# A change to a kernel

A Trainium2 kernel in Tile. Each change is traced through the code before it is run; then its result is given, and at the end why.

## The inputs

From the reference program:

~~~python
D_MODEL = 1024
BATCH = 1
SEQ = 1024
DEPTH = 1
N_M = 4
HD_M = 128
MW = N_M * HD_M
MLSTM_CHUNK = 128
CONV_W = 5
N_A = 4
HD_A = 64
AW = N_A * 2 * HD_A
D_MIX = MW + AW
Q_BLOCK = 128
REL_BUCKETS = 32
REL_MAX_DIST = 128
D_FF = 4 * D_MODEL
EPS = 1e-6
C_QK_M = 0
C_V_M = 2 * MW
C_O_M = 3 * MW
C_G = 4 * MW
C_Q_A = C_G + 4 * N_M
C_K_A = C_Q_A + AW
C_V_A = C_K_A + AW
D_IN = C_V_A + AW
kernel_name = 'hybrid_mlstm_diffattn_block'
_drawn_inputs = setup_inputs
def setup_inputs(seed: int = 0) -> dict:
    key = jax.random.key(seed)
    ks = jax.random.split(key, 20)
    f32 = jnp.float32
    nrm = lambda k, s, sc: jax.random.normal(k, s, f32) * sc
    forget_base = jnp.array([0.0, 1.0, 0.0, 1.0], f32)[:, None] * jnp.linspace(3.0, 6.0, N_M, dtype=f32)[None, :]
    return {
        'x': nrm(ks[0], (BATCH, SEQ, D_MODEL), 1.0),
        'norm1_g': 1.0 + nrm(ks[1], (DEPTH, D_MODEL), 0.02),
        'w_in': nrm(ks[2], (DEPTH, D_MODEL, D_IN), D_MODEL ** -0.5),
        'conv_w': nrm(ks[3], (DEPTH, CONV_W, 2 * MW), CONV_W ** -0.5),
        'conv_b': nrm(ks[4], (DEPTH, 2 * MW), 0.01),
        'gate_b': forget_base[None] + nrm(ks[5], (DEPTH, 4, N_M), 0.1),
        'mlstm_norm_g': 1.0 + nrm(ks[6], (DEPTH, MW), 0.02),
        'q_norm_g': 1.0 + nrm(ks[7], (DEPTH, HD_A), 0.02),
        'k_norm_g': 1.0 + nrm(ks[8], (DEPTH, HD_A), 0.02),
        'lambdas': nrm(ks[9], (DEPTH, 4, HD_A), 0.1),
        'diff_norm_g': 1.0 + nrm(ks[10], (DEPTH, AW), 0.02),
        'rel_bias': nrm(ks[11], (REL_BUCKETS, N_A), 0.5),
        'w_out': nrm(ks[12], (DEPTH, D_MIX, D_MODEL), D_MIX ** -0.5),
        'norm2_g': 1.0 + nrm(ks[13], (DEPTH, D_MODEL), 0.02),
        'w_ff1': nrm(ks[14], (DEPTH, D_MODEL, D_FF), D_MODEL ** -0.5),
        'w_ff2': nrm(ks[15], (DEPTH, D_FF, D_MODEL), D_FF ** -0.5),
    }
def setup_inputs(seed=0):
    import zlib
    import numpy as np
    out = dict(_drawn_inputs(seed))
    spreads = {}
    factors = {'conv_b': 8.0,
     'mlstm_norm_g': 7.942,
     'q_norm_g': 5.437,
     'k_norm_g': 5.831,
     'lambdas': 5.165,
     'diff_norm_g': 5.466,
     'norm2_g': 3.322}
    for name, (base, spread) in spreads.items():
        noise = np.random.default_rng([zlib.crc32(name.encode()), seed]).standard_normal(out[name].shape)
        drawn = base * np.exp(spread * noise) if base else spread * noise
        out[name] = __import__('jax').numpy.asarray(drawn.astype(out[name].dtype))
    for name, factor in factors.items():
        out[name] = (out[name] * factor).astype(out[name].dtype)
    return out
~~~

## The kernel

This version passes the check below. Parts that the changes do not touch are left out, as marked.

~~~python
import math
from contextlib import ExitStack, nullcontext
import concourse.bass as bass
import concourse.tile as tile
from concourse import mybir
from concourse._compat import with_exitstack
from concourse.masks import make_identity
F32 = mybir.dt.float32
F32R = mybir.dt.float32r
AF = mybir.ActivationFunctionType
ALU = mybir.AluOpType
PSUM = bass.MemoryType.PSUM
P = 128
S = 1024
D = 1024
KT = D // P
NC = S // P
NH = 4
HB = 512
EPS = 1e-6
# ... lines 21 to 26 stand in the diff
V_CB = 48
V_MG = 56
V_DG = 60
V_G2 = 64
V_QG = 72
V_KG = 73
V_GI = 74
V_GF = 75
# ... lines 35 to 37 left out
def hybrid_block_kernel(ctx: ExitStack, tc: tile.TileContext, xT, w_v, w_kg, w_c, w_va, w_qa, w_o, w_1, w_2, vec, rel, onehot, outT):
    nc = tc.nc
    const = ctx.enter_context(tc.tile_pool(reuse_waits="tile", name="const", bufs=1))
    m_dram = tc.dram_tile([64, P], F32, name="m_dram")
    sc_dram = tc.dram_tile([64, P], F32, name="sc_dram")
    dec_dram = tc.dram_tile([64, 1], F32, name="dec_dram")
    bt_dram = tc.dram_tile([NH, 2048], F32, name="bt_dram")
    vm_dram = tc.dram_tile([NC, P, 512], F32, name="vm_dram")
    va_dram = tc.dram_tile([NC, P, 512], F32, name="va_dram")
# ... lines 47 to 52 stand in the diff
    ones = const.tile([P, P], F32, name="ones")
    nc.gpsimd.memset(ones, 1.0)
    vecs = const.tile([P, V_N], F32, name="vecs")
    nc.sync.dma_start(vecs[:, 0:V_CW], vec[:, 0:V_CW])
    def vcol(i, n=1):
        return vecs[:, i : i + n]
    cst = const.tile([P, 32], F32, name="cst")
    lnk = cst[:, 0:1]
    nc.gpsimd.memset(lnk, 0.5 * math.log(P))
    one11 = ones[0:1, 0:1]
# ... lines 63 to 69 stand in the diff
        nc.vector.tensor_scalar(dg, vcol(V_DG, 4), math.sqrt(P) * (1.0 - LAM_INIT), None, op0=ALU.mult)
        nc.vector.tensor_scalar(g2, vcol(V_G2, 8), math.sqrt(D), None, op0=ALU.mult)
        nc.vector.tensor_scalar(nqk, vcol(V_QG), vcol(V_KG), -8.0, op0=ALU.mult, op1=ALU.mult)
        for i in range(2):
            l = vcol(V_LM + 128 * i, 64)
            nc.vector.tensor_tensor_reduce(
                l, l, vcol(V_LM + 128 * i + 64, 64), 1.0, 0.0, ALU.mult, ALU.add, lms[:, i : i + 1]
            )
        nc.scalar.activation(lms, lms, AF.Exp)
        nc.vector.tensor_tensor(nlam, lms[:, 1:2], lms[:, 0:1], op=ALU.subtract)
        nc.vector.tensor_scalar(nlam, nlam, -LAM_INIT, None, op0=ALU.add)
# ... lines 81 to 84 left out
    actx = ExitStack()
    apool = actx.enter_context(tc.tile_pool(reuse_waits="tile", name="apool", bufs=1))
    hhi = [apool.tile([P, S], F32R, name=f"hhi{k}") for k in range(KT)]
    hlo = [apool.tile([P, S], F32R, name=f"hlo{k}") for k in range(KT)]
    rb = apool.tile([P, S], F32, name="rb")
    rcol = apool.tile([P, NC], F32, name="rcol")
    def split_tiles(pool, tag, bufs, raw_pool, raw_bufs, lo_eng, name, width=1024):
        raw = raw_pool.tile([P, width], F32, tag="raw", name=f"raw_{name}", bufs=raw_bufs)
        hi = pool.tile([P, width], F32R, tag=f"{tag}h", name=f"hi_{name}", bufs=bufs)
        lo = pool.tile([P, width], F32R, tag=f"{tag}l", name=f"lo_{name}", bufs=bufs)
        def load(src, at, n):
            sl = slice(at, at + n)
            nc.sync.dma_start(raw[:, sl], src[:, sl])
            with issued():
                nc.scalar.activation(hi[:, sl], raw[:, sl], AF.Copy)
            lo_eng.tensor_tensor(lo[:, sl], raw[:, sl], hi[:, sl].bitcast(F32), op=ALU.subtract)
        return hi, lo, load
    def split(pool, src, tag, raw_pool, bufs, raw_bufs, lo_eng, name):
        hi, lo, load = split_tiles(pool, tag, bufs, raw_pool, raw_bufs, lo_eng, name)
        load(src, 0, 1024)
        return hi, lo
    latest = [None]
    copied, earlier = [None], []
    def act(*args, **kw):
        copied[0] = nc.scalar.activation(*args, **kw).ins
    def issued():
        i = earlier[-4] if len(earlier) >= 4 else None
        return tc.issue_after(i) if i is not None else nullcontext()
    loaded = [None]
    def mm3(out, ahi, alo, bhi, blo, start, stop):
        nc.tensor.matmul(out, ahi, bhi, start=start, stop=False)
        nc.tensor.matmul(out, ahi, blo, start=False, stop=False)
        latest[0] = nc.tensor.matmul(out, alo, bhi, start=False, stop=stop).ins
    w2ctx, wctx = ExitStack(), ExitStack()
    wpools = [(w2ctx.enter_context(tc.tile_pool(reuse_waits="tile", name="wpool2", bufs=1)), 2)]
    wpools.append((wctx.enter_context(tc.tile_pool(reuse_waits="tile", name="wpool3", bufs=1)), 3))
    wturn = [0]
    def wstage(name, lo_eng):
        pool, bufs = wpools[0 if len(wpools) == 1 or wturn[0] % 5 < 2 else 1]
        wturn[0] += 1
        return split_tiles(pool, "w", bufs, wpools[0][0], 2, lo_eng, name, 1056)
    def wsplit(src, name, lo_eng=None, n=1024):
        hi, lo, load = wstage(name, lo_eng or nc.gpsimd)
        load(src, 0, n)
        return hi[:, 0:n], lo[:, 0:n]
    gctx = ExitStack()
    gp = gctx.enter_context(tc.tile_pool(reuse_waits="tile", name="gates", bufs=1, side="right"))
    kgctx = ExitStack()
    kgp = kgctx.enter_context(tc.tile_pool(reuse_waits="tile", name="kgp", bufs=1, side="right"))
    sctx = ExitStack()
    stp = sctx.enter_context(tc.tile_pool(reuse_waits="tile", name="start", bufs=2, side="right"))
    with tc.tile_pool(reuse_waits="tile", name="ps0", bufs=8, space=PSUM) as ps0:
        acc = stp.tile([P, S], F32, name="acc", bufs=1)
        pv = [ps0.tile([P, HB], F32, tag="pv", name=f"pv{t}") for t in range(NC)]
        for _ in range(12):
            nc.tensor.matmul(pv[0][:, 0:P], ones, ones, start=True, stop=True)
        for k in range(KT):
            parts = (4, 2)[k] if k < 2 else 1
            n = S // parts
# ... lines 144 to 146 left out
            for i in range(parts):
                sl = slice(i * n, (i + 1) * n)
                if k == 0 and i == 0:
                    wload(w_v[0], 0, HB)
                elif k > 1 and k % 2 == 0:
                    wload(w_v[k // 2], 0, 1024)
                load = nc.sync.dma_start(xt[:, sl], xT[k][:, sl])
                if k == 0 and i == parts - 1:
                    wload(w_v[0], HB, HB)
                nc.scalar.activation(hhi[k][:, sl], xt[:, sl], AF.Copy, scale=vcol(V_G1 + k))
                nc.vector.scalar_tensor_tensor(
                    hlo[k][:, sl], xt[:, sl], vcol(V_G1 + k), hhi[k][:, sl].bitcast(F32), op0=ALU.mult, op1=ALU.subtract
                )
            if k == 0:
                nc.gpsimd.tensor_tensor(acc, xt, xt, op=ALU.mult)
            else:
                sq = stp.tile([P, S], F32, tag="sq", name=f"sq{k}")
                if k < 2:
                    nc.gpsimd.tensor_tensor(sq, xt, xt, op=ALU.mult)
                else:
                    nc.scalar.activation(sq, xt, AF.Square)
                nc.gpsimd.tensor_tensor(acc, acc, sq, op=ALU.add)
            o = (k % 2) * HB
            ops = [(hhi[k], whi), (hlo[k], whi), (hhi[k], wlo)]
            order = [(t, i) for i in range(3) for t in range(NC)] if k == 0 else [(t, i) for t in range(NC) for i in range(3)]
            for t, i in order:
                a, b = ops[i]
                nc.tensor.matmul(
                    pv[t], a[:, t * P : (t + 1) * P], b[:, o : o + HB], start=k == 0 and i == 0, stop=k == KT - 1 and i == 2
# ... lines 176 to 182 left out
        for t in range(NC):
            if t % 2 == 0:
                nc.scalar.activation(vr[t], pv[t], AF.Copy)
            else:
                nc.vector.tensor_copy(vr[t], pv[t])
    mctx = ExitStack()
    psM = mctx.enter_context(tc.tile_pool(reuse_waits="tile", name="psM", bufs=2, space=PSUM))
    psctxA = ExitStack()
    psA = psctxA.enter_context(tc.tile_pool(reuse_waits="tile", name="psA", bufs=2, space=PSUM))
    pending = []
    rate = [1, 1]
    def step():
# ... lines 195 to 197 left out
        with tc.issue_after(latest[0]):
            while n > 0 and pending:
                try:
                    next(pending[0])
# ... lines 202 to 207 left out
    def proj(src, name):
        earlier.append(copied[0])
        whi, wlo = wsplit(src, name)
        p = psA.tile([P, S], F32, tag="pj", name=f"pj_{name}")
        for half in range(2):
            sl = slice(half * HB, (half + 1) * HB)
            for k in range(KT):
                kk = slice(k * P, (k + 1) * P)
                mm3(p[:, sl], whi[:, kk], wlo[:, kk], hhi[k][:, sl], hlo[k][:, sl], k == 0, k == KT - 1)
# ... lines 217 to 219 left out
    def head_norm(pool, src, z, t, name):
        zt = z
# ... lines 222 to 236 left out
    def head_turn(pool, tag, bufs, z, g, is_q):
        dst = q_dram if is_q else k_dram
# ... lines 239 to 241 left out
        for h in range(NH):
# ... lines 243 to 246 left out
            if is_q:
                pr = p.rearrange("p (b t) -> p b t", t=P)[:, :, ::-1]
                zv = zz.rearrange("p i (b t) -> p i b t", t=P)
# ... lines 250 to 264 left out
    def distance_bias():
# ... lines 266 to 272 left out
        for i in range(4):
            sl = slice(i * HB, (i + 1) * HB)
# ... lines 275 to 283 left out
    def first_norms():
        pc = psM.tile([P, HB], F32, tag="sA", name="prc")
# ... lines 286 to 297 left out
    zs = [kgp.tile([P, 4, HB], F32, tag="z", name=f"z{i}", bufs=2) for i in range(2)]
    pkg = {}
    for t in range(NC):
        if t < NC - 1:
# ... lines 302 to 304 left out
            for n, (k, a, j) in enumerate((k, a, j) for k in range(KT) for a in ts for j in range(2)):
                tt = slice(a * P, (a + 1) * P)
                hi, lo = wkg[k // 2]
# ... lines 308 to 339 left out
        nc.scalar.activation(w, w, AF.Exp, scale=-1.0)
# ... lines 341 to 366 left out
        for (rows, _), at in zip(dirs, (P - 1, 0)):
# ... lines 368 to 405 left out
        for (rows, _), at in zip(dirs, (P - 1, 0)):
# ... lines 407 to 417 left out
        for i, (src, dst) in enumerate(((u, ucol), (ws, wcol), (fl, fcol))):
# ... lines 419 to 421 left out
    def row_block(src, name, lo_eng, done):
        w = [wsplit(src[i], f"{name}{i}", lo_eng) for i in range(4)]
        for tp in range(NC // 2):
            p = psA.tile([P, S], F32, tag="pj", name=f"p{name}{tp}")
            last = tp == NC // 2 - 1
            order = [(j, k) for k in range(KT) for j in range(2)] if last else [(j, k) for j in range(2) for k in range(KT)]
# ... lines 428 to 442 left out
    zs.append(kgp.tile([P, 4, HB], F32, tag="z", name="z2", bufs=2))
# ... lines 444 to 454 left out
    mpool = mpctx.enter_context(tc.tile_pool(reuse_waits="tile", name="mpool", bufs=1, side="right"))
# ... lines 456 to 471 left out
    def mlstm(h, q, k):
# ... lines 473 to 476 left out
        idx = lambda d, c: d * 32 + h * 8 + c
        kts = []
        for g in range(2):
# ... lines 480 to 483 left out
            kt = mpool.tile([P, HB], F32, tag="kt", name=f"kt{h}{g}", bufs=2)
# ... lines 485 to 517 left out
        for g in range(2):
# ... lines 519 to 538 left out
            for i in range(4):
                sl = slice((4 * g + i) * P, (4 * g + i + 1) * P)
# ... lines 541 to 550 left out
        for g in range(2):
            e, qs = es[g]
            to = mpool.tile([P, 4, 2, 129], F32, tag="to", name=f"to{h}{g}", bufs=2)
            for i in range(4):
                c = 4 * g + i
                sl = slice(i * P, (i + 1) * P)
# ... lines 557 to 580 left out
            nc.gpsimd.tensor_tensor(hf, hf, nd[:, 12:16][:, :, None].to_broadcast([P, 4, P]), op=ALU.mult)
            tos.append(to)
            yield
        turns.append(mlstm_turn(h, tos))
    def mlstm_turn(h, tos):
        for g in range(2):
# ... lines 587 to 590 left out
            mf = mpool.tile([P, HB], F32, tag="kt", name=f"mf{h}{g}", bufs=2)
            act(mf, po, AF.Copy, scale=mg[:, h : h + 1])
# ... lines 593 to 595 left out
    for h in range(NH):
        q = conv(h, "q")
        k = conv(4 + h, "k")
        pending.append(mlstm(h, q, k))
    def va_done(t, p):
        vt = z1[:, t % 4]
        nc.scalar.activation(vt, p, AF.Copy, scale=rcol[:, t : t + 1])
# ... lines 603 to 605 left out
    pending.append(turns.pop())
    drain()
    mpctx.close()
    gctx.close()
    psctxA.close()
    mctx.close()
    wctx.close()
    wpools.pop()
    bctx = ExitStack()
    tpool = bctx.enter_context(tc.tile_pool(reuse_waits="tile", name="tpool", bufs=1, side="right"))
    mix = [[None] * KT for _ in range(2)]
    mix[0][NH:] = [tpool.tile([P, 2, HB], F32R, name=f"mix0{NH + h}") for h in range(NH)]
    spctx = ExitStack()
    spool = spctx.enter_context(tc.tile_pool(reuse_waits="tile", name="spool", bufs=1))
    psctx = ExitStack()
    psB = psctx.enter_context(tc.tile_pool(reuse_waits="tile", name="psB", bufs=1, space=PSUM))
    for tag, bufs in (("pl", 2), ("pav", 1), ("pw", 1)):
        psB.tile([P, S if tag == "pl" else HB], F32, tag=tag, name=f"{tag}_first", bufs=bufs)
    def output_gates():
        for h in range(NH):
            whi, wlo = wsplit(w_c[8 + h], f"o{h}", nc.vector if h < 2 else nc.gpsimd)
            for g in range(2):
                sl = slice(g * HB, (g + 1) * HB)
                p = psB.tile([P, HB], F32, tag="pw", name=f"po{h}{g}")
                for k in range(KT):
                    kt = slice(k * P, (k + 1) * P)
                    mm3(p, whi[:, kt], wlo[:, kt], hhi[k][:, sl], hlo[k][:, sl], k == 0, k == KT - 1)
# ... lines 633 to 637 left out
                nc.vector.tensor_tensor(so, p, rb[:, sl], op=ALU.mult)
                nc.scalar.activation(so, so, AF.Tanh, scale=0.5)
                nc.vector.scalar_tensor_tensor(so, so, 1.0, mf, op0=ALU.add, op1=ALU.mult)
                mm = spool.tile([P, 2, HB], F32R, tag="mm", name=f"mm{h}{g}")
                nc.scalar.activation(mm[:, 0], so, AF.Copy)
                nc.gpsimd.tensor_tensor(mm[:, 1], so, mm[:, 0].bitcast(F32), op=ALU.subtract)
# ... lines 644 to 648 left out
    for half in range(2):
        for h in range(NH):
            head = Item()
            for qi in range(4):
                it = Item()
                it.h, it.half, it.qi, it.qb, it.head = h, half, qi, 4 * half + qi, head
                items.append(it)
    def att_load(it):
        h, half, hd = it.h, it.half, it.head
# ... lines 658 to 666 left out
        first = h * 2048 + 128 * (4 - 4 * half)
        nc.sync.dma_start(hd.toe, bass.AP(tensor=bt_dram.tensor, offset=bt_dram.offset + first, ap=[[1, P], [1, NTOE]]))
        hd.v = tpool.tile([P, NC, P], F32, tag="v", name=f"v{half}{h}", bufs=2)
        nc.sync.dma_start(hd.v, va_dram[:, :, h * P : (h + 1) * P].rearrange("c p v -> p c v"))
    def att_logits(it):
# ... lines 672 to 674 left out
        for m in range(2):
            pl = psB.tile([P, S], F32, tag="pl", name=f"pl{qb}{h}{m}", bufs=2)
            for i in range(2):
                for kh in range(2):
                    sl = slice(kh * HB, (kh + 1) * HB)
                    nc.tensor.matmul(
                        pl[:, sl], hd.q[:, m, i, qi * P : (qi + 1) * P], hd.kk[:, m, sl], start=i == 0, stop=i == 1
# ... lines 682 to 684 left out
            nc.vector.tensor_tensor_reduce(
                lt, pl, hd.toe[:, off : off + S], 1.0, 3.0e38, ALU.add, ALU.min, sm[:, m : m + 1]
            )
            nc.scalar.activation(lt, lt, AF.Exp, bias=sm[:, m : m + 1], scale=-1.0, accum_out=sm[:, 2 + m : 3 + m])
            it.l.append(lt)
    def att_values(it):
        h, qb, sm = it.h, it.qb, it.sm
        s0, s1, rc = sm[:, 2:3], sm[:, 3:4], sm[:, 4:5]
        nc.vector.reciprocal(rc, s1)
        nc.vector.tensor_scalar(rc, rc, s0, nlam, op0=ALU.mult, op1=ALU.mult)
        a = it.l[0]
        nc.vector.scalar_tensor_tensor(a, it.l[1], rc, a, op0=ALU.mult, op1=ALU.add)
        ats = []
        for j2 in range(2):
            pa = psB.tile([P, HB], F32, tag="pa", name=f"pa{qb}{h}{j2}", bufs=2)
            for j in range(4):
                nc.tensor.transpose(pa[:, j * P : (j + 1) * P], a[:, (4 * j2 + j) * P : (4 * j2 + j + 1) * P], ident)
            at = tpool.tile([P, HB], F32, tag="at", name=f"at{qb}{h}{j2}", bufs=2)
            if j2 == 0:
                nc.vector.tensor_copy(at, pa)
            else:
                nc.scalar.activation(at, pa, AF.Copy)
            ats.append(at)
        pav = psB.tile([P, HB], F32, tag="pav", name=f"pav{qb}{h}")
        for c in range(NC):
            at = ats[c // 4][:, (c % 4) * P : (c % 4 + 1) * P]
            nc.tensor.matmul(pav[:, 0:P], at, it.head.v[:, c], start=c == 0, stop=c == NC - 1)
        it.on = tpool.tile([P, P], F32, tag="on", name=f"on{qb}{h}", bufs=6)
        nc.scalar.activation(it.on, pav[:, 0:P], AF.Square, accum_out=sm[:, 5:6])
        nc.gpsimd.tensor_scalar(sm[:, 6:7], s0, s0, P * EPS, op0=ALU.mult, op1=ALU.mult)
        nc.gpsimd.tensor_tensor(sm[:, 7:8], sm[:, 5:6], sm[:, 6:7], op=ALU.add)
        rsqrt(sm[:, 7:8], sm[:, 7:8], 1)
        nc.vector.tensor_scalar(it.on, pav[:, 0:P], sm[:, 7:8], None, op0=ALU.mult)
    def att_turn(items):
        h, half = items[0].h, items[0].half
        po = psB.tile([P, HB], F32, tag="pav", name=f"pt{half}{h}")
        for it in items:
            nc.tensor.transpose(po[:, it.qi * P : (it.qi + 1) * P], it.on, ident)
        pr = po.rearrange("p (b t) -> p b t", t=P)[:, :, ::-1]
        mv = mix[half][NH + h].rearrange("p i (b t) -> p i b t", t=P)
        nc.scalar.activation(mv[:, 0], pr, AF.Copy, scale=dg[:, h : h + 1])
# ... lines 726 to 733 stand in the diff
            nc.gpsimd.dma_start(mix[half][h], mx_dram[h][half])
    r2, acc = {}, {}
    def out_product(half, psum):
        sl = slice(half * HB, (half + 1) * HB)
        acc[half] = opool.tile([P, HB], F32, tag="yacc", name=f"yacc{half}")
        order = (0, 1, 2, 3, 4, 5, 6, 7) if half == 0 else (4, 5, 6, 0, 1, 2, 3, 7)
        ps, ws = {}, {}
        def load(n):
            if n < KT:
                ws[n] = split(opool, w_o[n], "wo", opool, 3, 2, nc.gpsimd if half == 0 else nc.vector, f"wo{half}{n}")
                if half == 0:
                    nc.sync.dma_start(y[half][n], xT[n][:, sl])
        def part(n, first, end):
            if first == 0:
# ... lines 748 to 751 left out
                ps[n] = psum(n)
            (whi, wlo), p = ws[n], ps[n]
            for j in range(first, end):
                k = order[j]
                kt = slice(k * P, (k + 1) * P)
                mm3(p, whi[:, kt], wlo[:, kt], mix[half][k][:, 0], mix[half][k][:, 1], j == 0, j == KT - 1)
# ... lines 758 to 761 left out
        else:
            part(0, 0, KT - 1)
            part(1, 0, KT // 2)
            yield
            part(1, KT // 2, KT - 1)
        for n in range(KT):
            if half == 1 and n < 2:
                part(n, KT - 1, KT)
            else:
                part(n, 0, KT // 2)
                yield
                part(n, KT // 2, KT)
            p = ps[n]
            yt = y[half][n]
            if half == 1:
                nc.sync.dma_start(yt, xT[n][:, sl])
            nc.vector.tensor_tensor(yt, p, yt, op=ALU.add)
            if n == 0:
                nc.scalar.activation(acc[half], yt, AF.Square)
            else:
# ... lines 782 to 809 stand in the diff
    for _ in range(5):
        step()
    rate[0] = 0.8
    for n in range(34):
        if n < 32:
            att_logits(items[n])
        if n % 4 == 1 and n + 3 < 32:
            with tc.issue_after(loaded[0]):
                att_load(items[n + 3])
        if n % 4 == 2 and n > 2:
            att_turn(items[n - 6 : n - 2])
        if n == 14:
            drain()
            spctx.close()
# ... lines 824 to 830 stand in the diff
            load_mix(0)
            work = out_product(0, lambda n: psB.tile([P, HB], F32, tag="pw", name=f"pw0{n}"))
            next(work)
        if n == 17:
            rate[0] = 1
            pending.append(work)
        step()
        if n > 1:
            att_values(items[n - 2])
# ... lines 840 to 909 stand in the diff
    o = np.zeros((32, 2048), np.float32)
    for i in range(2047):
        d = i - 1023
        n = sum(abs(d) >= f for f in first)
        o[n + (16 if d > 0 else 0), i] = -1.0
    return o
def kernel(x, norm1_g, w_in, conv_w, conv_b, gate_b, mlstm_norm_g, q_norm_g, k_norm_g, lambdas,
           diff_norm_g, rel_bias, w_out, norm2_g, w_ff1, w_ff2):
    import numpy as np
    import concourse.bacc as bacc
    from concourse.bass_utils import run_bass_kernel_spmd
    w = np.asarray(w_in)[0]
    def ctile(m):
        n = m.shape[1] // P
        return np.ascontiguousarray(m.reshape(-1, P, n, P).transpose(2, 1, 0, 3)).reshape(n, P, -1)
    def block(m):
        return np.ascontiguousarray(m.reshape(4, 2, P, 512).transpose(0, 2, 1, 3)).reshape(4, P, 1024)
# ... lines 927 to 944 left out
    ins = {
        "xT": np.ascontiguousarray(np.asarray(x)[0].T).reshape(KT, P, S),
        "w_v": block(w[:, 1024:1536]),
        "w_kg": kg.reshape(4, P, 1056),
        "w_c": ctile(cols),
        "w_va": block(w[:, 3088:3600]),
        "w_qa": block(w[:, 2064:2576]),
        "w_o": ctile(np.asarray(w_out)[0]),
        "w_1": ctile(np.asarray(w_ff1)[0]),
        "w_2": np.ascontiguousarray(np.asarray(w_ff2)[0]).reshape(N_FF, P, 1024),
        "vec": vec,
# ... lines 956 to 962 stand in the diff
        args.append(nc.dram_tensor(f"in_{name}_dram", a.shape, mybir.dt.from_np(a.dtype), kind="ExternalInput").ap())
    out = nc.dram_tensor("out_0_dram", (KT, P, S), F32, kind="ExternalOutput").ap()
    with tile.TileContext(nc) as tc:
        hybrid_block_kernel(tc, *args, out)
    r = run_bass_kernel_spmd(nc, [arrays], core_ids=[0])
    got = r.results[0]["out_0_dram"]
    return np.ascontiguousarray(np.asarray(got).reshape(D, S).T).reshape(1, S, D)
~~~

## The check

Each version is built for the chip and then run in the instruction-level simulator with its race detector on. The run must end, and the outputs must be finite and agree with the reference within bounds. A version can fail by a data race, a semaphore race, a deadlock, NaN or inf, wrong values, a read of memory that it has not written, or a refusal by the build. The simulator fills memory that was never written with NaN and refuses most reads of bytes that still belong to an earlier tile. Tile gives a tile its slot at its first write; tiles of one tag take their slots in the order in which the code first writes them, while other ready work may be reordered; a deadlock over slots is found when the kernel is built. The race detector takes semaphore waits and drains, with what follows from them, as order. Queue order serves between TensorE's matmuls and transposes, except in the row-tile case below; on another engine it does not order a compute instruction's write after an earlier compute instruction's read, whatever the distance. It also counts as data races, when nothing orders them, two engines on one PSUM bank and 32-partition quadrant, reads included; two matmuls from different row tiles of one tiling mode into one bank and quadrant; and two Pool instructions in which different Q7 cores both read or both write the same 16 partitions, the cores being counted from each operand's start partition. A wait on an engine's compute instruction covers its earlier compute instructions. Most reads of SBUF or PSUM bytes last written under another tensor's name are refused, padding included.

## Change 1, to the kernel above

~~~diff
--- before.py
+++ after.py
@@ -21,6 +21,8 @@
 LAM_INIT = 0.8 - 0.6 * math.exp(-0.3 * 0)
 BIG = 1e30
 N_FF = 32
+N_PAIR = N_FF // 2
+N_FIRST = 6
 NTOE = 1408
 V_G1 = 0
 V_CW = 8
@@ -47,6 +49,9 @@
     k_dram = [[tc.dram_tile([2, 64, 2, HB], F32, name=f"k_dram{h}{g}") for g in range(2)] for h in range(NH)]
     q_dram = [[tc.dram_tile([64, 2, 2, HB], F32, name=f"q_dram{h}{g}") for g in range(2)] for h in range(NH)]
     mf_dram = [[tc.dram_tile([P, HB], F32, name=f"mf_dram{h}{g}") for g in range(2)] for h in range(NH)]
+    y_dram = [[tc.dram_tile([P, HB], F32, name=f"y_dram{l}{n}") for n in range(KT)] for l in range(2)]
+    x_dram = [tc.dram_tile([P, HB], F32, name=f"x_dram{c}") for c in range(N_FIRST)]
+    g_dram = [[tc.dram_tile([2, P, HB], F32, name=f"g_dram{i}_{j}") for j in range(N_PAIR // 2)] for i in range(7)]
     mx_dram = [[tc.dram_tile([P, 2, HB], F32, name=f"mx_dram{h}{g}") for g in range(2)] for h in range(NH)]
     ident = const.tile([P, P], F32, name="ident")
     make_identity(nc, ident)
@@ -63,7 +68,7 @@
     mhalf = const.tile([P, 16], F32, name="mhalf")
     nc.gpsimd.memset(mhalf, -0.5)
     def rsqrt(out, x, n):
-        nc.gpsimd.tensor_tensor(out, x, mhalf[:, 0:n], op=ALU.pow)
+        return nc.gpsimd.tensor_tensor(out, x, mhalf[:, 0:n], op=ALU.pow)
     mg, dg, g2, nqk, lms, nlam = (cst[:, a:b] for a, b in ((4, 8), (8, 12), (12, 20), (20, 21), (22, 24), (24, 25)))
     def parameters():
         nc.vector.tensor_scalar(mg, vcol(V_MG, 4), 0.5 * math.sqrt(P), None, op0=ALU.mult)
@@ -726,8 +731,6 @@
         nc.vector.scalar_tensor_tensor(
             mv[:, 1], pr, dg[:, h : h + 1], mv[:, 0].bitcast(F32), op0=ALU.mult, op1=ALU.subtract
         )
-    uhi = [[None] * KT for _ in range(2)]
-    ulo = [[None] * KT for _ in range(2)]
     def load_mix(half):
         for h in range(NH):
             mix[half][h] = opool.tile([P, 2, HB], F32R, tag=f"mix{h}", name=f"mix{half}{h}")
@@ -782,28 +785,21 @@
                 sq = opool.tile([P, HB], F32, tag="ysq", name=f"ysq{half}{n}", bufs=1)
                 nc.scalar.activation(sq, yt, AF.Square)
                 nc.vector.tensor_tensor(acc[half], acc[half], sq, op=ALU.add)
-            if half == 1:
-                second_norm(half, n)
+            nc.scalar.dma_start(y_dram[half][n], yt)
             yield
     def row_norms(half):
-        pc = psF.tile([P, HB], F32, tag="pf", name=f"pr2{half}", bufs=3)
+        pc = psF.tile([P, HB], F32, tag="q2", name=f"pr2{half}")
         for t in range(4):
             nc.tensor.matmul(pc[:, t : t + 1], acc[half][:, t * P : (t + 1) * P], ones[:, 0:1], start=True, stop=True)
-        rc = opool.tile([P, 4], F32, name=f"rc2{half}")
+        rc = mpool2.tile([P, 4], F32, tag="rc", name=f"rc2{half}")
         nc.vector.tensor_scalar(rc, pc[:, 0:4], D * EPS, None, op0=ALU.add)
         rsqrt(rc, rc, 4)
         yield
-        p = psF.tile([P, HB], F32, tag="pf", name=f"pb2{half}", bufs=3)
+        p = psF.tile([P, HB], F32, tag="q3", name=f"pb2{half}")
         for t in range(4):
             nc.tensor.matmul(p[:, t * P : (t + 1) * P], rc[:, t : t + 1].to_broadcast([P, P]), ident, start=True, stop=True)
-        r2[half] = upool.tile([P, HB], F32, name=f"r2{half}")
+        r2[half] = mpool2.tile([P, HB], F32, tag=("v", "w")[half], name=f"r2{half}")
         nc.vector.tensor_copy(r2[half], p)
-    def second_norm(half, n):
-        hi = uhi[half][n] = upool.tile([P, HB], F32R, name=f"uhi{half}{n}")
-        lo = ulo[half][n] = upool.tile([P, HB], F32R, name=f"ulo{half}{n}")
-        g = g2[:, n : n + 1]
-        nc.scalar.activation(hi, y[half][n], AF.Copy, scale=g)
-        nc.vector.scalar_tensor_tensor(lo, y[half][n], g, hi.bitcast(F32), op0=ALU.mult, op1=ALU.subtract)
     att_load(items[0])
     pending.append(output_gates())
     rate[0] = 1
@@ -824,7 +820,8 @@
             w2ctx.close()
             actx.close()
             ypool = ctx.enter_context(tc.tile_pool(reuse_waits="tile", name="ypool", bufs=1))
-            y = [[ypool.tile([P, HB], F32, name=f"y0_{n}") for n in range(KT)]]
+            yq = [[ypool.tile([P, 2, HB], F32, tag=f"y0_{j}", name=f"y0_{j}") for j in range(KT // 2)]]
+            y = [[yq[0][n // 2][:, n % 2] for n in range(KT)]]
             cctx = ExitStack()
             opool = cctx.enter_context(tc.tile_pool(reuse_waits="tile", name="opool", bufs=1))
             mix[1][NH:] = [opool.tile([P, 2, HB], F32R, name=f"mix1{NH + h}") for h in range(NH)]
@@ -840,70 +837,424 @@
     drain()
     load_mix(1)
     def psum1(n):
-        tag, bufs = (("pw", 1), ("pa", 2))[n] if n < 2 else ("pf", 3)
-        return (psB if n < 2 else psF).tile([P, HB], F32, tag=tag, name=f"pw1{n}", bufs=bufs)
+        if n < 2:
+            return psB.tile([P, HB], F32, tag=("pw", "pa")[n], name=f"pw1{n}", bufs=n + 1)
+        return psF.tile([P, HB], F32, tag=f"q{4 + n % 4}", name=f"pw1{n}")
     work = out_product(1, psum1)
     next(work)
     att_turn(items[28:32])
     bctx.close()
-    upool = ctx.enter_context(tc.tile_pool(reuse_waits="tile", name="upool", bufs=1, side="right"))
-    y.append([upool.tile([P, HB], F32, name=f"y1_{n}") for n in range(KT)])
+    mctx2, fctx = ExitStack(), ExitStack()
+    mpool2 = mctx2.enter_context(tc.tile_pool(reuse_waits="tile", name="mpool2", bufs=1, side="right"))
+    y1pool = mctx2.enter_context(tc.tile_pool(reuse_waits="tile", name="y1pool", bufs=1, side="right"))
+    xctx = ExitStack()
+    xpool = xctx.enter_context(tc.tile_pool(reuse_waits="tile", name="xpool", bufs=1, side="right"))
+    yq.append([y1pool.tile([P, 2, HB], F32, tag=f"y1_{j}", name=f"y1_{j}") for j in range(KT // 2)])
+    y.append([yq[1][n // 2][:, n % 2] for n in range(KT)])
+    def parts(pool, name, shape, tag=None, bufs=1):
+        return [pool.tile(shape, F32R, tag=f"{tag or name}{x}", name=f"{name}{x}", bufs=bufs) for x in "hl"]
+    def cut_hi(dst, src, idx=slice(None)):
+        nc.scalar.activation(dst[0][idx], src, AF.Copy)
+    def cut_lo(dst, src, idx=slice(None)):
+        nc.vector.tensor_tensor(dst[1][idx], src, dst[0][idx].bitcast(F32), op=ALU.subtract)
+    def cut(*args):
+        cut_hi(*args)
+        cut_lo(*args)
+    xf = {i: parts(xpool, f"x{i}", [P, 4, HB]) for i in (1, 2)}
+    wa = [parts(mpool2, f"wa{i}", [P, 2, HB]) for i in range(2)]
+    wb, we = (parts(mpool2, n, [P, 2, HB]) for n in ("wb", "we"))
+    wd = [parts(mpool2, f"wd{i}", [P, HB]) for i in range(2)]
+    raw_e, raw_o = {}, {}
+    def load_e(c, again=False):
+        raw_e[c] = mpool2.tile([P, 2, HB], F32, tag="re", name=f"re{c}{'b' if again else ''}", bufs=2)
+        nc.sync.dma_start(raw_e[c].rearrange("p a b -> p (a b)"), w_1[2 * c])
+    def load_o(c):
+        if c % 2 == 0:
+            raw_o[c] = mpool2.tile([P, 2, HB], F32, tag="ro", name=f"ro{c}")
+        else:
+            raw_o[c] = ypool.tile([P, 2, HB], F32, tag="y0_0", name=f"ro{c}")
+        nc.sync.dma_start(raw_o[c].rearrange("p a b -> p (a b)"), w_1[2 * c + 1])
+    def w_a(c):
+        return (*wa, wb, we)[c] if c < 4 else wa[c % 2]
+    def normed(l, j):
+        for n in (2 * j, 2 * j + 1):
+            nc.vector.scalar_tensor_tensor(y[l][n], y[l][n], g2[:, n : n + 1], r2[l], op0=ALU.mult, op1=ALU.mult)
+    def block(k, l):
+        return [yq[l][2 * k], yq[l][2 * k + 1]]
+    def x_part(i, src, j):
+        return xf[i], src[j], (slice(None), slice(2 * j, 2 * j + 2))
+    load_e(0)
+    load_e(1)
     next(work)
     psctx.close()
     psF = ctx.enter_context(tc.tile_pool(reuse_waits="tile", name="psF", bufs=1, space=PSUM))
+    norms = row_norms(0)
+    next(norms)
     for n, _ in enumerate(work):
         if n == 1:
-            norms = row_norms(0)
-            next(norms)
-        if n == 3:
             next(norms, None)
-        if n < 4:
-            second_norm(0, 2 * n)
-            second_norm(0, 2 * n + 1)
-    w1s, ffs = {}, {}
-    def ff_in(f, half, between=None):
-        if f not in w1s:
-            w1s[f] = split(upool, w_1[f], "w1", upool, 2, 2, nc.gpsimd, f"w1_{f}")
-        w1h, w1l = w1s[f]
-        p = psF.tile([P, HB], F32, tag="pf", name=f"pf{f}{half}", bufs=3)
-        for k in range(KT):
+        if 2 <= n < 6:
+            j = n - 2
+            normed(0, j)
+            cut(*x_part(1 + j // 2, block(j // 2, 0), j % 2))
+        if 5 <= n < 9:
+            cut(w_a(n - 5), raw_e[n - 5])
+            if n < 7:
+                load_e(n - 3)
+    cctx.close()
+    x2pool = fctx.enter_context(tc.tile_pool(reuse_waits="tile", name="x2pool", bufs=1))
+    xf |= {i: parts(x2pool, f"x{i}", [P, 4, HB]) for i in (3, 6, 5, 7, 4)}
+    order = ctx.enter_context(ExitStack())
+    order.enter_context(tc.manual_schedule())
+    table = []
+    def when(t, f, *args):
+        table.append((t, len(table), f, args))
+    bank = {}
+    def product(p, wf, wi, i, start, stop):
+        for k in range(4):
             kt = slice(k * P, (k + 1) * P)
-            mm3(p, w1h[:, kt], w1l[:, kt], uhi[half][k], ulo[half][k], k == 0, k == KT - 1)
-            if between is not None and k == KT // 2 - 1:
-                next(between, None)
-        return p
-    def ff_square(p, f, half):
-        r = upool.tile([P, HB], F32, tag="r", name=f"r{f}{half}", bufs=2)
-        nc.vector.scalar_tensor_tensor(r, p, 0.0, r2[half], op0=ALU.max, op1=ALU.mult)
-        sh = fpool.tile([P, HB], F32R, tag="sh", name=f"sh{f}{half}", bufs=6)
-        sl = fpool.tile([P, HB], F32R, tag="sl", name=f"sl{f}{half}", bufs=6)
-        s = upool.tile([P, HB], F32, tag="s", name=f"s{f}{half}", bufs=2)
-        nc.gpsimd.tensor_tensor(s, r, r, op=ALU.mult)
-        nc.scalar.activation(sh, s, AF.Copy)
-        nc.vector.tensor_tensor(sl, s, sh.bitcast(F32), op=ALU.subtract)
-        ffs[f, half] = sh, sl
+            wh, wl = (x[wi][:, kt] for x in wf)
+            xh, xl = (x[:, k] for x in xf[i])
+            go = start and k == 0
+            nc.tensor.matmul(p, wh, xh, start=go, stop=False, skip_group_check=True)
+            nc.tensor.matmul(p, wh, xl, start=False, stop=False, skip_group_check=True)
+            nc.tensor.matmul(p, wl, xh, start=False, stop=stop and k == 3, skip_group_check=True)
+    def psum(c, x):
+        q = 4 * (c % 2) + x
+        if x == 0 and c < N_FIRST:
+            q = (0, 1, 4, 5, 6, 7)[c]
+        bank[c, x] = psF.tile([P, HB], F32, tag=f"q{q}", name=f"m{c}_{x}")
+        return bank[c, x]
+    at = lambda i: (slice(None), i)
+    ops = {
+        1: lambda c: product(psum(c, 0), w_a(c), at(0), 1, True, True),
+        2: lambda c: product(bank[c, 0], w_a(c), at(1), 2, False, True),
+        6: lambda c: product(psum(c, 1), wb, at(0), 6, True, True),
+        5: lambda c: product(psum(c, 2), we, at(1), 5, True, True),
+        7: lambda c: product(psum(c, 3), we, at(0), 7, True, True),
+        3: lambda c: product(bank[c, 2], wb, at(1), 3, False, True),
+        4: lambda c: product(bank[c, 3], wd[c % 2], at(slice(None)), 4, False, True),
+    }
+    ends_at, begin = {}, {}
+    for c in range(N_FIRST):
+        when(max(2 * c - 1, 0), ops[1], c)
+        ends_at[1, c] = max(2 * c, 1)
+        t = min(2 * c + 2, 2 * N_FIRST - 1)
+        when(t, ops[2], c)
+        ends_at[2, c] = t + 1
+    t = 2 * N_FIRST
+    for c in range(N_PAIR):
+        begin[c] = t
+        for i in (6, 5, 7, 3, 4) if c < N_FIRST else (1, 6, 5, 7, 2, 3, 4):
+            when(t, ops[i], c)
+            t += 1
+            ends_at[i, c] = t
+    begin[N_PAIR] = T2 = t
+    t1, tv, tw, sq1, sq2, gs1, gs2 = {}, {}, {}, {}, {}, {}, {}
+    sub, add = ALU.subtract, ALU.add
+    def mlp_tile(tag, c, bufs=1):
+        return mpool2.tile([P, HB], F32, tag=tag, name=f"{tag}_{c}", bufs=bufs)
+    def store(i, c, src):
+        nc.sync.dma_start(g_dram[i - 1][c // 2][c % 2], src)
+    def relu2(t, src=None):
+        nc.scalar.activation(t, t if src is None else src, AF.Relu)
+        nc.scalar.activation(t, t, AF.Square)
+    def keep1(c):
+        t1[c] = mlp_tile("x1", c, 2)
+        nc.scalar.activation(t1[c], bank[c, 0], AF.Copy)
+    def first_sq1(c):
+        sq1[c] = mlp_tile("v", f"s{c}")[:, None]
+        relu2(sq1[c][:, 0], bank[c, 0])
+    def new_sq1(c):
+        sq1[c] = y1pool.tile([P, 2, HB], F32, tag="y1_0", name=f"sq1_{c}")
+    def s11(c):
+        new_sq1(c)
+        relu2(sq1[c][:, 0], bank[c, 0])
+    def again_x1(c):
+        t1[c] = mlp_tile("x1", f"b{c}", 2)
+        nc.sync.dma_start(t1[c], x_dram[c])
+    def again_s11(c):
+        new_sq1(c)
+        nc.sync.dma_start(sq1[c][:, 0], g_dram[0][c // 2][c % 2])
+    def make_v(c):
+        tv[c] = mlp_tile("v", c)
+        nc.vector.tensor_tensor(tv[c], bank[c, 1], t1[c], op=sub)
+    def make_w(c):
+        tw[c] = mlp_tile("w", c)
+        nc.vector.tensor_tensor(tw[c], tv[c], bank[c, 2], op=sub)
+    def c22(c):
+        sq2[c] = y1pool.tile([P, 2, HB], F32, tag="y1_1", name=f"sq2_{c}")
+        nc.vector.tensor_tensor(sq2[c][:, 1], tw[c], bank[c, 3], op=sub)
+    def c12(c):
+        nc.vector.tensor_tensor(sq1[c][:, 1], bank[c, 2], tv[c], op=sub)
+    def c21(c):
+        nc.vector.tensor_tensor(sq2[c][:, 0], tv[c], bank[c, 3], op=sub)
+    def sums1(c):
+        gs1[c] = y1pool.tile([P, 2, HB], F32, tag="y1_2", name=f"gs1_{c}")
+        nc.vector.tensor_tensor(gs1[c][:, 0], sq2[c][:, 1], sq1[c][:, 1], op=sub)
+        nc.vector.tensor_tensor(gs1[c][:, 1], sq1[c][:, 0], sq1[c][:, 1], op=sub)
+    def sums2(c):
+        gs2[c] = y1pool.tile([P, 2, HB], F32, tag="y1_3", name=f"gs2_{c}")
+        nc.vector.tensor_tensor(gs2[c][:, 0], sq2[c][:, 1], gs1[c][:, 1], op=add)
+    def sums3(c):
+        nc.vector.tensor_tensor(gs2[c][:, 1], gs2[c][:, 0], sq2[c][:, 0], op=sub)
+    for c in range(N_PAIR):
+        e = {i: ends_at[i, c] + 0.01 for i in ops}
+        when(e[1], keep1, c)
+        if c < N_FIRST:
+            when(e[1] + 0.6, lambda c: nc.sync.dma_start(x_dram[c], t1[c]), c)
+            when(e[2], first_sq1, c)
+            when(e[2] + 0.9, lambda c: store(1, c, sq1[c][:, 0]), c)
+            when(begin[c] - (0.6 if c > 0 else 2), again_x1, c)
+            when(begin[c] + 1.2, again_s11, c)
+        else:
+            when(e[2], s11, c)
+            when(e[2] + 0.9, lambda c: store(1, c, sq1[c][:, 0]), c)
+        when(e[6], make_v, c)
+        when(e[5], make_w, c)
+        when(e[7], c22, c)
+        when(e[7] + 0.3, lambda c: relu2(sq2[c][:, 1]), c)
+        when(e[7] + 1.1, lambda c: store(3, c, sq2[c][:, 1]), c)
+        when(e[3], c12, c)
+        when(e[3] + 0.3, lambda c: relu2(sq1[c][:, 1]), c)
+        when(e[4], c21, c)
+        when(e[4] + 0.3, lambda c: relu2(sq2[c][:, 0]), c)
+        when(e[4] + 0.28, sums1, c)
+        when(e[4] + 0.8, sums2, c)
+        when(e[4] + 1.3 if c + 1 < N_FIRST else e[4] + 1.4, sums3, c)
+        for d, i, f in ((0.9, 7, lambda c: gs1[c][:, 0]), (0.95, 5, lambda c: gs1[c][:, 1]), (1.0, 2, lambda c: sq2[c][:, 0]),
+                        (1.3, 6, lambda c: gs2[c][:, 0]), (1.9, 4, lambda c: gs2[c][:, 1])):
+            when(e[4] + d, lambda c, i, f: store(i, c, f(c)), c, i, f)
+    def sum_s(c):
+        nc.vector.tensor_tensor(raw_o[c][:, 1], raw_o[c][:, 0], raw_o[c][:, 1], op=add)
+    def sum_7(c):
+        nc.vector.tensor_tensor(raw_o[c][:, 0], raw_o[c][:, 0], raw_e[c][:, 0], op=add)
+    def sum_u(c):
+        nc.vector.tensor_tensor(raw_e[c][:, 0], raw_e[c][:, 0], raw_o[c][:, 1], op=add)
+    def sum_3(c):
+        nc.vector.tensor_tensor(raw_e[c][:, 1], raw_e[c][:, 1], raw_e[c][:, 0], op=add)
+    parts_of = {
+        "a": lambda c: (w_a(c), raw_e[c]),
+        "d": lambda c: (wd[c % 2], raw_o[c][:, 1]),
+        "u": lambda c: (wb, raw_e[c][:, 0], at(0)),
+        "3": lambda c: (wb, raw_e[c][:, 1], at(1)),
+        "e": lambda c: (we, raw_o[c]),
+    }
+    def when_cut(hi, lo, x, c):
+        when(hi, lambda: cut_hi(*parts_of[x](c)))
+        when(lo, lambda: cut_lo(*parts_of[x](c)))
+    def when_sum(t, f, c):
+        when(t, f, c)
+    for n in range(1, N_PAIR):
+        b = begin[n - 1]
+        if n == 1:
+            when_cut(b + 2.2, b + 2.45, "d", n)
+            when(b + 2.5, sum_s, n)
+            when(b + 2.6, sum_7, n)
+            when(b + 3.1, sum_u, n)
+            when_cut(b + 3.45, b + 4.3, "u", n)
+            when(b + 4.4, sum_3, n)
+            when_cut(b + 3.8, b + 5.35, "e", n)
+            when_cut(b + 5.4, b + 5.9, "3", n)
+        elif n <= N_FIRST:
+            when_cut(b + 0.9, b + 1.55, "d", n)
+            when(b + 1.6, sum_s, n)
+            when(b + 2.3, sum_7, n)
+            when(b + 2.31, sum_u, n)
+            when_cut(b + 2.55, b + 2.8, "u", n)
+            when(b + 3.3, sum_3, n)
+            when_cut(b + 2.9, b + 3.55, "e", n)
+            when_cut(b + 4.02, b + 4.25, "3", n)
+        else:
+            when_cut(b + 2.5, b + 3.3, "d", n)
+            when(b + 3.35, sum_s, n)
+            when(b + 4.3, sum_7, n)
+            when(b + 4.35, sum_u, n)
+            when(b + 4.4, sum_3, n)
+            when_cut(b + 5.3, b + 5.6, "e", n)
+            when_cut(b + 5.8, b + 6.2, "u", n)
+            when_cut(b + 7.5, b + 8.1, "3", n)
+        if n >= N_FIRST:
+            when_cut(b + 1.5, b + 2.1, "a", n)
+        if n + 1 < N_PAIR:
+            free = begin[n] + (1.2 if n > N_FIRST else 0.9 if n == 1 else 0)
+            if n > 1:
+                when(free, load_e, n + 1, n + 1 < N_FIRST)
+            when(begin[n] - (2 if n > 2 else 0), load_o, n + 1)
+    b11, b21, b12, b22 = block(0, 0), block(1, 0), block(0, 1), block(1, 1)
+    def diff(out, a, b, op, j):
+        nc.vector.tensor_tensor(out[j], a[j], b[j], op=op)
     norms = row_norms(1)
-    first = [ff_in(0, 0, norms)]
-    next(norms, None)
-    first.append(ff_in(1, 0))
-    cctx.close()
-    fpool = ctx.enter_context(tc.tile_pool(reuse_waits="tile", name="fpool", bufs=1))
-    for ch in range(N_FF // 2):
-        w2s = [split(fpool, w_2[2 * ch + i], "w2", fpool, 4, 3, nc.vector if ch == 0 else nc.gpsimd, f"w2_{2 * ch + i}") for i in range(2)]
-        for half in range(2):
-            for i in range(2):
-                f = 2 * ch + i
-                p = first[i] if ch == 0 and half == 0 else ff_in(f, half)
-                ff_square(p, f, half)
-        for half in range(2):
-            for n in range(KT):
-                nn = slice(n * P, (n + 1) * P)
-                p = psF.tile([P, HB], F32, tag="p2", name=f"p2{ch}{half}{n}", bufs=5)
-                for i in range(2):
-                    mm3(p, w2s[i][0][:, nn], w2s[i][1][:, nn], *ffs[2 * ch + i, half], i == 0, i == 1)
-                nc.vector.tensor_tensor(y[half][n], p, y[half][n], op=ALU.add)
-                if ch == N_FF // 2 - 1:
-                    nc.sync.dma_start(outT[n][:, half * HB : (half + 1) * HB], y[half][n])
+    when(1.0, next, norms)
+    when(2.0, next, norms, None)
+    for j, t in enumerate((2.4, 3.6, 4.1, 4.6)):
+        when(t, normed, 1, j)
+    when(0.1, load_e, 4)
+    when(0.2, load_o, 0)
+    when_cut(3.0, 3.2, "a", 4)
+    when(3.1, load_e, 5)
+    when_cut(5.0, 5.15, "a", 5)
+    when(5.0, load_e, 0, True)
+    when(7.0, load_e, 1, True)
+    def when_x(hi, lo, i, src, j):
+        when(hi, lambda: cut_hi(*x_part(i, src, j)))
+        when(lo, lambda: cut_lo(*x_part(i, src, j)))
+    for j in range(2):
+        d = 0.45 * j
+        when(5.6 + d, diff, b11, b11, b12, sub, j)
+        when_x(5.1 + d, 6.5 + d, 3, b22, j)
+        when(7.4 + d, diff, b12, b22, b12, sub, j)
+        when(8.3 + d, diff, b22, b22, b11, add, j)
+        when_x(8.9 + d, 9.2 + d, 6, b22, j)
+        when_x(6.9 + d, 10.95 + d, 5, b11, j)
+        when_x(9.9 + d, 12.9 + d, 7, b12, j)
+        when(14.02 + 2 * d, diff, b21, b22, b21, sub, j)
+        when_x(14.3 + 2 * d, 14.5 + 2 * d, 4, b21, j)
+    when_cut(8.2, 10.05, "d", 0)
+    when(10.1, sum_s, 0)
+    when(10.2, sum_7, 0)
+    when(10.3, sum_u, 0)
+    when_cut(10.5, 10.9, "u", 0)
+    when_cut(10.95, 11.8, "e", 0)
+    when(12.3, sum_3, 0)
+    when_cut(12.4, 12.7, "3", 0)
+    when(11.4, load_o, 1)
+    NJ = N_PAIR // 2
+    steps = [(i, j) for i in (1, 6, 2, 5, 7, 3, 4) for j in range(NJ)]
+    step_at = {ij: T2 + 2 * s for s, ij in enumerate(steps)}
+    za, zs, zd, zt = [None] * NJ, [None] * NJ, [None] * NJ, {}
+    zpools = {}
+    def open_za():
+        xctx.close()
+        zpools["a"] = mctx2.enter_context(tc.tile_pool(reuse_waits="tile", name="zapool", bufs=1, side="right"))
+    def open_z():
+        fctx.close()
+        zpools["z"] = ctx.enter_context(tc.tile_pool(reuse_waits="tile", name="zpool", bufs=1))
+    when(ends_at[2, N_PAIR - 1], open_za)
+    when(T2, open_z)
+    def z_tile(name, tag, bufs=1, pool="z"):
+        return zpools[pool].tile([P, 2, HB], F32, tag=tag, name=name, bufs=bufs)
+    def z_load(t, j, row, col):
+        f = 4 * j + col
+        nc.sync.dma_start(t, w_2[f : f + 3 : 2, :, row * HB : (row + 1) * HB].rearrange("c p n -> p c n"))
+        return t
+    def load_za(j):
+        za[j] = z_load(z_tile(f"za{j}", f"za{j}", pool="a"), j, 0, 0)
+    def load_zs(j):
+        zs[j] = z_load(z_tile(f"zs{j}", f"zs{j}"), j, 1, 0)
+    def load_zd(j):
+        zd[j] = z_load(z_tile(f"zd{j}", f"zd{j}"), j, 1, 1)
+    def load_zt(i, j):
+        zt[i, j] = z_load(z_tile(f"zt{i}_{j}", "zt", 3), j, 0, 1)
+    def z_add(t, a, b):
+        nc.vector.tensor_tensor(t[0], a[0], b[0], op=add)
+    def z_seven(j):
+        zt[7, j] = z_tile(f"zt7_{j}", "zt", 3)
+        nc.vector.tensor_tensor(zt[7, j], za[j], zd[j], op=sub)
+    zsum = {
+        6: lambda j: nc.vector.tensor_tensor(za[j], za[j], zs[j], op=add),
+        3: lambda j: nc.vector.tensor_tensor(zt[3, j], zt[3, j], za[j], op=add),
+        7: z_seven,
+    }
+    zsrc = {1: lambda j: za[j], 6: lambda j: za[j], 5: lambda j: zs[j], 4: lambda j: zd[j]}
+    graw = {}
+    def fetch(s):
+        i, j = steps[s]
+        graw[s] = ypool.tile([P, 2, HB], F32, tag=f"y0_{(s + 1) % 4}", name=f"g{i}_{j}")
+        nc.sync.dma_start(graw[s], g_dram[i - 1][j].rearrange("c p t -> p c t"))
+    def g_part(s):
+        return (wb, we)[s % 2], graw[s]
+    def z_part(s):
+        i, j = steps[s]
+        return wa[s % 2], zsrc[i](j) if i in zsrc else zt[i, j]
+    banks = {}
+    def z_step(s):
+        i, j = steps[s]
+        x = 4 * (i in (6, 5, 3))
+        if i in (1, 6, 5, 7) and j == 0:
+            for n in range(4):
+                banks[x + n] = psF.tile([P, HB], F32, tag=f"q{x + n}", name=f"z{i}_{n}")
+        loop = [(b, n) for b in range(2) for n in range(4)]
+        if j == NJ - 1:
+            loop = [(b, n) for n in range(4) for b in range(2)]
+        for b, n in loop:
+            p = banks[x + n]
+            nn = slice(n * P, (n + 1) * P)
+            wh, wl = (t[:, b, nn] for t in z_part(s)[0])
+            gh, gl = (t[:, b] for t in g_part(s)[0])
+            go = i in (1, 6, 5, 7) and j == 0 and b == 0
+            end = j == NJ - 1 and b == 1
+            nc.tensor.matmul(p, wh, gh, start=go, stop=False, skip_group_check=True)
+            nc.tensor.matmul(p, wh, gl, start=False, stop=False, skip_group_check=True)
+            nc.tensor.matmul(p, wl, gh, start=False, stop=end, skip_group_check=True)
+    res = {}
+    def y1_half(n, name):
+        return y1pool.tile([P, HB], F32, tag=name, name=name)
+    def residual(k, l, n):
+        res[k, l, n] = zpools["z"].tile([P, HB], F32, tag="res", name=f"res{k}{l}_{n}", bufs=4)
+        nc.sync.dma_start(res[k, l, n], y_dram[l][4 * k + n])
+    def out(k, l, n, src):
+        nc.sync.dma_start(outT[4 * k + n][:, l * HB : (l + 1) * HB], src)
+    zx, zv = {}, {}
+    def room(d, n, name, tag):
+        if n % 2 == 0:
+            t = y1pool.tile([P, 2, HB], F32, tag=f"y1_{tag + n // 2}", name=f"{name}{n}")
+            d[n], d[n + 1] = t[:, 0], t[:, 1]
+    def finish(i, n):
+        if i == 1:
+            room(zx, n, "zx", 0)
+            nc.scalar.activation(zx[n], banks[n], AF.Copy)
+        elif i == 6:
+            room(zv, n, "zv", 2)
+            nc.vector.tensor_tensor(zv[n], banks[4 + n], zx[n], op=sub)
+        elif i == 2:
+            r = res[0, 0, n]
+            nc.vector.tensor_tensor(r, banks[n], r, op=add)
+        elif i == 5:
+            nc.vector.tensor_tensor(zx[n], zv[n], banks[4 + n], op=sub)
+            nc.gpsimd.tensor_tensor(zx[n], zx[n], res[1, 1, n], op=add)
+        elif i == 7:
+            nc.vector.tensor_tensor(zx[n], zx[n], banks[n], op=sub)
+            nc.gpsimd.tensor_tensor(res[0, 1, n], res[0, 1, n], zv[n], op=sub)
+        elif i == 3:
+            r = res[0, 1, n]
+            nc.vector.tensor_tensor(r, banks[4 + n], r, op=add)
+        else:
+            nc.vector.tensor_tensor(zv[n], zv[n], banks[n], op=sub)
+    stored = {2: (0, 0, lambda n: res[0, 0, n]), 7: (1, 1, lambda n: zx[n]), 3: (0, 1, lambda n: res[0, 1, n]), 4: (1, 0, lambda n: zv[n])}
+    wanted = {2: (0, 0, 0), 5: (1, 1, 2), 7: (0, 1, 2), 4: (1, 0, 2)}
+    for s, (i, j) in enumerate(steps):
+        t = T2 + 2 * s
+        b = t - 2 if s > 0 else t - 1
+        when(t, z_step, s)
+        when(b + 0.05, lambda s: cut_hi(*g_part(s)), s)
+        if i in zsum:
+            when(b + 0.05, zsum[i], j)
+        when(b + 0.5, lambda s: cut_lo(*g_part(s)), s)
+        when(b + 0.55, lambda s: cut_hi(*z_part(s)), s)
+        when(b + 1.0, lambda s: cut_lo(*z_part(s)), s)
+        when(max(t - 6.5 - 0.5 * (s < 8), T2 - 1.95 + 0.02 * s), fetch, s)
+        if i == 1:
+            when(max(t - 6.4, T2 - 1.94 + 0.02 * s), load_za, j)
+            when(T2 + 2 * j + 3.2, load_zs, j)
+            when(T2 + 2 * j + 8.2, load_zd, j)
+        if i == 6:
+            when(b - 0.6, lambda j: nc.vector.tensor_tensor(zs[j], zs[j], zd[j], op=add), j)
+        if i in (2, 3):
+            when(t - 6.4, load_zt, i, j)
+        if i in wanted and 0 <= j - wanted[i][2] < 4:
+            when(t + 0.2, residual, *wanted[i][:2], j - wanted[i][2])
+        if i == 4 and 3 <= j < 7:
+            when(t + 0.3, lambda n: nc.gpsimd.tensor_tensor(zv[n], zv[n], res[1, 0, n], op=add), j - 3)
+        if j == NJ - 1:
+            for n in range(4):
+                f = t + 2.01 + 1.5 + 2 * n if i != 4 else t + 0.5 * (n + 1) + 0.01
+                when(f, finish, i, n)
+                if i in stored:
+                    when(f + 0.3, lambda k, l, src, n: out(k, l, n, src(n)), *stored[i], n)
+    for _, _, f, args in sorted(table, key=lambda x: x[:2]):
+        f(*args)
+    mctx2.close()
 def _onehot():
     import numpy as np
     first = [1, 2, 3, 4, 5, 6, 7, 8, 12, 16, 23, 32, 46, 64, 91]
@@ -956,7 +1307,7 @@
         "rel": np.ascontiguousarray(rel_bias),
         "onehot": _onehot(),
     }
-    nc = bacc.Bacc("TRN2", target_bir_lowering=False, num_devices=1)
+    nc = bacc.Bacc("TRN2", target_bir_lowering=False, num_devices=1, dynamic_dma_scratch_size=8192)
     arrays, args = {}, []
     for name, a in ins.items():
         arrays[f"in_{name}_dram"] = a
~~~

### Trace

1. The hunks in order.
 - Constants `N_PAIR = 16` and `N_FIRST = 6`.
 - DRAM tiles `y_dram`, `x_dram`, `g_dram`.
 - `rsqrt` now returns its instruction.
 - `uhi`, `ulo` and `second_norm` are removed.
 - `out_product` stores y rows to `y_dram` on the scalar queue.
 - `row_norms` moves to PSUM tags q2 and q3 and to `mpool2`.
 - `y` becomes views of `[P,2,HB]` tiles with tags y0_j and y1_j.
 - `psum1` uses tags q4 to q7.
 - The MLP becomes a time table under `tc.manual_schedule()`: seven products per block for `w_1`, then for `w_2`.
 - The DMA scratch is set to 8192.

2. Is the seven-product algebra right? `raw_e` holds A11 and A12, `raw_o` holds A21 and A22.
 - `sum_s`: o1 = A21+A22. `sum_7`: o0 = A21+A11. `sum_u`: e0 = A11+A21+A22. `sum_3`: e1 = A12+e0.
 - The x side: b11 becomes B11-B12, b12 becomes B22-B12, b22 becomes B22+B11-B12, b21 becomes b22-B21.
 - v = m6-m1. c22 = v-m5-m7, c12 = m5+m3-v, c21 = v-m7-m4.
 - This is Winograd's form with the first row of A negated. C12 = m5+m3-v carries the sign back, so the algebra closes.

3. Do partial sums get read before the bank accumulates further? For c=0, `begin[0]` = 12. Products 6,5,7,3,4 run at 12,13,14,15,16.
 - `make_w` at 14.01 reads bank 2 before product 3 at 15. `c22` at 15.01 reads bank 3 before product 4 at 16.
 - The continuing matmuls have `start=False`. The Trainium skill's PSUM page says a matmul without `first_mm` adds where the bit is set, and allows a synchronised read in the middle of a group. Each open product has its own q bank, so no other start clears it. Closed.

4. PSUM tags: the first blocks use q 0,1,4,5,6,7 for c=0..5. The last, q7, is read by `first_sq1(5)` at 12.01, and block 1 asks for q7 only after `begin[1]` = 17. q1 (c=1) is read last at 5.01 and asked for at 12. Row norms take q2 and q3 at 1.0 and 2.0, before their use at 13 and 14. Closed.

5. `acc[1]` lives in `opool`, closed before `when(1.0, next, norms)` reads it. Is that a stale read? The x2pool tiles over that space are first written at 5.1 (`x3`), and slots go out at first write, after the accessor at 1.0. `psum1`'s tile for n=1 is likewise used after `psctx.close()`. The printed order closes it.

6. Slots of `v`: r2[0], then `first_sq1` for c=0..5. The c=5 store is at 12.91 and `make_v(0)` comes at 13.01. `w`: r2[1] is last read at 4.6 and `make_w(0)` is at 14.01. `y1_0`: b12's first tile is last read at 12.9 (`x7` low part, j=0), and `again_s11(0)` is at 13.2. `y1_1` is last read at 13.35 and taken at 15.01. `x1`, two slots: `keep1(3)` is stored at 6.61, and b0 takes its slot at 10. All close.

7. Slots of `re`, `bufs=2`. The calls to `load_e`, in order:
 - before the table: 0, 1, then 2 and 3 by `if n < 7: load_e(n-3)` at n=5 and 6;
 - in the table: 4 at 0.1, 5 at 3.1, `0b` at 5.0, `1b` at 7.0;
 - then the loop: `if n > 1: when(free, load_e, n + 1, n + 1 < N_FIRST)`, where n=2 loads 3 again, n=3 loads 4 again, n=4 loads 5 again, n=5 loads 6, and so on.

 Blocks 0, 1, 3, 4 and 5 are loaded twice. Is block 2 loaded a second time? That would be n=1, and the guard `n > 1` skips it. The expression for `free` still has a case `0.9 if n == 1`, which nothing uses. No other line loads `re` for block 2.

8. Who then reads `raw_e[2]`? For n=2, b = `begin[1]` = 17: `sum_7` at 19.3 reads `raw_e[2][:, 0]`, `sum_u` at 19.31 updates it, `when_cut(b + 2.55, ...,"u", 2)` reads it, and `sum_3` at 20.3 reads `[:, 1]`. All refer to the first tile `re2`, because the dictionary entry was never replaced. So `re2`'s accessors run to about 21.25 (`"3"` low part).

9. Who takes `re2`'s slot? The order is 0,1,2,3,4,5 over two slots. `re0` is released after `cut(w_a(0), raw_e[0])` and `re1` likewise after its cut; `raw_e[0]` and `raw_e[1]` are later rebound to 0b and 1b. `re2` and `re3` hold the two slots, and `re4` at table time 0.1 needs one. `re3` is last read by `cut(w_a(3), raw_e[3])` at n=8, since `load_e(3, True)` rebinds it at `begin[2]` = 22 before `sum_7` of n=3 reads it. `re4` could therefore take `re3`'s slot, if slots are free-list, and this must be followed on.

10. With `re2` pinned until 21.25, one slot remains: `re4` (cut at 3.0 and 3.2, done before 5 loads at 3.1? no). `re5` is first written at 3.1, while `cut_lo` of `raw_e[4]` is at 3.2, later in the manual order. So at 3.1 one slot is held by `re2` and the other by `re4`. `re5` waits for a release that comes only from instructions placed after it. Under a strictly rotating choice the cycle is already at 0.1. Either way the later `0b` at 5.0 and `1b` at 7.0 are both alive through about 17 to 22, and two slots cannot hold them beside `re2`.

11. Can the wait be met in another order? `re2`'s last readers need `raw_o[2]` and come after `sum_u(1)`, which needs `1b`, which needs a slot. They also stand behind `cut_hi` of block 4 and 5 on the same engines' streams. The manual order forbids moving them earlier. The cycle holds on every schedule, and slot deadlocks are found at build.

12. The remaining places, briefly. `ro` for block 1 in `y0_0` at 11.4 follows b11's last read (10.95 for j=0). `open_za` at T2-2 precedes `load_za` at T2-1.94, and `open_z` at T2 precedes `load_zs`. The Pool ops in `finish` touch SBUF only. The phase after T2 is near the space limit: `16+84+76+32` = 208 KiB plus const, against 224-8 = 216 KiB; const cannot be summed, its lines being partly left out, but the printed ones come to a few KiB.

13. Forecast: the certain fault is the missing reload of block 2, which keeps the first `re2` tile alive past four later tiles of a two-slot tag. A stale-data read would need the slot to be handed over, but release depends on all accessors, so the tile blocks it instead. A slot deadlock at build is expected first.

Verdict before the run: it deadlocks (chance of passing: 3 in 100).

### Result

The version deadlocked.

~~~text
DeadlockException: Deadlock detected!
Tile re1b_6189 (needed by I-6190, InstDMACopy from kernel.py::870) is waiting for a slot of tag 're' of pool 'mpool2' (bufs=2); all of that tag's slots are held by re0b_6147, re2_5871.
Tile v_s3_6230 (needed by I-6231, InstActivation from kernel.py::960) is waiting for a slot of tag 'v' of pool 'mpool2' (bufs=1); all of that tag's slots are held by v_s2_6191.
If the tiles on a line above must be live at the same time, raise bufs= for their tag or give some of them another tag.
  line 1316, in kernel: with tile.TileContext(nc) as tc:
~~~

## Trying a fix

Steps 7 and 8 found it: block 2 is never reloaded, so `re2_5871` and `re0b_6147` hold both slots of 're' and `re1b_6189` waits. The `v_s3_6230` line follows: `v_s2_6191` is stored behind that blocked load. The guard `if n > 1:` must go.

~~~diff
--- before.py
+++ after.py
@@ -1079,6 +1079,5 @@
         if n + 1 < N_PAIR:
             free = begin[n] + (1.2 if n > N_FIRST else 0.9 if n == 1 else 0)
-            if n > 1:
-                when(free, load_e, n + 1, n + 1 < N_FIRST)
+            when(free, load_e, n + 1, n + 1 < N_FIRST)
             when(begin[n] - (2 if n > 2 else 0), load_o, n + 1)
     b11, b21, b12, b22 = block(0, 0), block(1, 0), block(0, 1), block(1, 1)
~~~

`re2` now ends with the early cut into `wb`. The loads `0b` and `1b` follow `re4` and `re5`. The new `re2b` at 17.9 takes the slot of `0b`, last read at 12.7, before `sum_7` at 19.3; `3b` at 22 takes that of `1b`, last read at 17.9. No space is added. The risk is a second fault in the long table, which the build had not reached. Chance of passing: 90 in 100.

The patched version passed the check.

The run confirms that with `re2b` loaded the build orders the whole table and the values agree; the patched version was not run on a chip. The patch cures the fault, since block 2's weights are loaded again for its sums, and gives up no part of the change. "The guard `if n > 1:` must go" is too strong: a separate `load_e(2, True)` placed after block 0's last cut and before `sum_7` of block 2 would serve too.

## Why change 1 failed

The rule comes from the message: a tile waits while all slots of its tag are held. The first `re2` has readers to 21.25, and `re0b` is read until 12.7.

The wait becomes a cycle through the queues. The load of `1b` at 7.0 stands on the sync queue ahead of `store(1, 2, ...)` at 7.91. That store reads the tile in the one `v` slot, so `first_sq1(3)` at 9.01 waits. It stands on ScalarE ahead of the high cuts `"u"` and `"3"` of block 0 (10.5, 12.4), which come before `re0b` is free.

Before the change `w1s[f]` kept the split of each `w_1[f]`, loaded once for both halves, and no raw tile was read again by a later block.

With the guard gone the first `re2` ends at its `w_a` cut before the table, which frees a slot for `1b`.

On a chip. The build stops while the instructions are being ordered, so no program exists and nothing reaches a chip.

The trace in hindsight. Steps 7 and 8 decided it: block 2 is never reloaded, so `re2` lives to 21.25.

Step 10 takes "`re5` waits for a release that comes only from instructions placed after it" for a cycle, and that is false: the low cut of `re4` does come later, at 3.2, but it is on VectorE, which a waiting sync load does not hold up. The message shows `re0b`, a later tile of the tag, already placed. That also refutes the cycle at 0.1 that step 10 draws from "a strictly rotating choice".

Step 10 is also false in "both alive through about 17 to 22": `0b` ends at 12.7 and `1b` at 17.9. The block is at 7.0.

Step 11 lacks the link that closes the cycle, through the `v` slot and the sync queue. Its talk of the cuts of blocks 4 and 5 does not supply it. Step 6 counts `v` among the slots that close, but that needs its stores to run, and `store(1, 2, ...)` stands behind the load that waits at 7.0. The patched version lets that load go, and the slots of step 6 then close.

To carry over. When tiles of a tag with few slots are reloaded under a dictionary name, list the reloads block by block with the last reader of each tile, and find any tile that a late reader keeps alive, as here where a guard skips the reload. Then follow the waiting load's queue to the instructions that must free the held slots.
